# A change to a kernel

A Trainium2 kernel in raw Bass. Each change is traced through the code before it is run; then its result is given, and at the end why.

## The inputs

From the reference program:

~~~python
D_MODEL = 1024
BATCH = 1
SEQ = 512
DEPTH = 1
DEC_BATCH = 8
DEC_SEQ = 16
PAST_LEN = 256
CHUNK = 64
Q_BLOCK = 128
N_HEADS = 8
QK_HEAD_DIM = 64
V_HEAD_DIM = 2 * QK_HEAD_DIM
ATTN_WIDTH = N_HEADS * V_HEAD_DIM
D_RNN = 1024
N_RNN_BLOCKS = 8
RNN_BLOCK = D_RNN // N_RNN_BLOCKS
CONV_WIDTH = 4
RG_C = 8.0
N_GROUPS = 4
EXPERTS_PER_GROUP = 4
N_EXPERTS = N_GROUPS * EXPERTS_PER_GROUP
TOP_K_IN_GROUP = 2
D_EXPERT = 512
N_BRANCHES = 2
EPS = 1e-6
Q_COLS = N_HEADS * 2 * QK_HEAD_DIM
K_COLS = N_HEADS * 2 * QK_HEAD_DIM
V_COLS = ATTN_WIDTH
IN_WIDTH = Q_COLS + K_COLS + V_COLS + 2 * D_RNN + N_BRANCHES * D_MODEL
kernel_name = 'hybrid_diffattn_rglru_hmoe_stream_step'
~~~

The reference program's inputs, by name, type and shape:

~~~text
x_prompt: float32 [1, 512, 1024]
x_sample: float32 [8, 16, 1024]
cache_k: float32 [1, 8, 256, 8, 2, 64]
cache_v: float32 [1, 8, 256, 8, 128]
state_conv: float32 [1, 8, 3, 1024]
state_rnn: float32 [1, 8, 1024]
norm1_g: float32 [1, 1024]
w_in: float32 [1, 1024, 7168]
lambda_q1: float32 [1, 64]
lambda_k1: float32 [1, 64]
lambda_q2: float32 [1, 64]
lambda_k2: float32 [1, 64]
subln_g: float32 [1, 128]
w_attn_proj: float32 [1, 1024, 1024]
conv_w: float32 [1, 4, 1024]
conv_b: float32 [1, 1024]
w_rg_a: float32 [1, 8, 128, 128]
b_rg_a: float32 [1, 1024]
w_rg_i: float32 [1, 8, 128, 128]
b_rg_i: float32 [1, 1024]
rg_lambda: float32 [1, 1024]
w_rnn_proj: float32 [1, 1024, 1024]
b_gate: float32 [1, 2048]
w_out: float32 [1, 1024, 1024]
norm2_g: float32 [1, 1024]
w_group: float32 [1, 1024, 4]
b_group: float32 [1, 4]
w_router: float32 [1, 1024, 16]
b_router: float32 [1, 16]
w1: float32 [1, 16, 1024, 512]
w3: float32 [1, 16, 1024, 512]
w2: float32 [1, 16, 512, 1024]
final_norm_g: float32 [1024]
~~~

## The kernel

This version passes the check below. Parts that the changes do not touch are left out, as marked.

~~~python
from contextlib import ExitStack
import numpy as np
import concourse.bass as bass
from concourse import mybir
F32 = mybir.dt.float32
I32 = mybir.dt.int32
ACT = mybir.ActivationFunctionType
ALU = mybir.AluOpType
AX = mybir.AxisListType
P = 128
D = 1024
KT = D // P
SEQ, NS, DS, PAST = 512, 8, 16, 256
NQ = SEQ // P
TOK = SEQ + NS * DS
TT = TOK // P
# ... lines 17 to 20 left out
NE = NG * EG
FE = 512
# ... lines 23 to 28 left out
NSEL = 2 * TOK
OVMAX = (NSEL - NE) // P
NBLK = NE + OVMAX
CREDIT = 1
# ... lines 33 to 37 left out
K_ID, K_ONE, K_TRI, K_SEL, K_M0, K_M1, K_MASKQ, K_MASKV, K_IND, K_MST, K_EID, K_BLK, K_TOK = (
    0, 128, 256, 384, 448, 449, 450, 578, 642, 898, 1026, 1042, 1051)
NK = K_TOK + TT
# ... lines 41 to 61 left out
class Chain:
    def __init__(self, eng, sem, start=0):
        self.eng, self.sem, self.base, self.n = eng, sem, start, 0
    def at(self, base):
        self.base, self.n = base, 0
    def __call__(self, ins):
        self.n += 1
        ins.then_inc(self.sem, 1)
        self.eng.wait_ge(self.sem, self.base + self.n)
def build(nc, A, O):
    top = ExitStack()
    with top:
        def sb(name, shape, dt=F32, ctx=top):
            return ctx.enter_context(nc.sbuf_tensor(name, shape, dt))
        def sem(name):
            return top.enter_context(nc.semaphore(name))
        bank = [top.enter_context(nc.psum_tensor(f"bank{i}", [P, 512], F32)) for i in range(8)]
        cst = sb("cst", [P, NK])
        ident = cst[:, K_ID:K_ID + P]
# ... lines 81 to 86 left out
        eps_t = sb("eps_t", [P, 1])
        xn2_d = nc.dram_tensor("xn2_scratch", (TOK, D), F32, kind="Internal").ap()
        idx_d = nc.dram_tensor("block_tokens", (NBLK * P, 1), I32, kind="Internal").ap()
        y_d = nc.dram_tensor("block_outputs", (NBLK * P, D), F32, kind="Internal").ap()
# ... lines 91 to 115 left out
        with nc.Block() as block:
            @block.sync
            def _(sp_):
                sp_.dma_start(cst[:, :], A["shape_constants"]).then_inc(cst_in, 16)
# ... lines 120 to 129 left out
                for i, n in enumerate(("lambda_q1", "lambda_k1", "lambda_q2", "lambda_k2")):
                    sp_.dma_start(lvec[:, i, :], A[n].to_broadcast([P, DH])).then_inc(lam_in, 16)
                sp_.dma_start(subln[:, :], A["subln_g"].rearrange("l d -> d l")).then_inc(lam_in, 16)
                sp_.wait_ge(zidx_set, 1)
                sp_.dma_start(idx_d.rearrange("(b p) o -> b (p o)", p=P), zidx[:, :]).then_inc(idx_zeroed, 16)
                sp_.wait_ge(idx_zeroed, 16)
            @block.gpsimd
            def _(pool):
# ... lines 138 to 140 left out
                for b in range(NE, NBLK):
                    pool.dma_start(y_d[b * P:(b + 1) * P, :], zero[:, :]).then_inc(y_zeroed, 16)
                pool.wait_ge(y_zeroed, 16 * OVMAX)
            @block.scalar
            def _(act):
# ... lines 146 to 151 left out
                nc.scalar.activation(ss1[:, 1, :], ss1[:, 0, :], ACT.Sqrt, scale=1.0 / D,
                                     bias=eps_t[:, 0:1]).then_inc(roots1, 1)
# ... lines 154 to 158 left out
            def _(dve):
                chain = Chain(dve, dve1)
                nc.vector.memset(eps_t[:, :], EPS).then_inc(eps_set, 1)
# ... lines 162 to 288 left out
        def wait_unit(eng, h, name):
            eng.wait_ge(pr_done, h * NU + (UNITS.index(name) + 1))
        with nc.Block() as block:
            @block.sync
            def _(sp_):
# ... lines 294 to 307 left out
                def store_kv(h, par):
                    sp_.wait_ge(pr_dve, CREDIT + h * len(ON_DVE) + TT)
                    for j, n in enumerate(("k", "v")):
# ... lines 311 to 315 left out
                        sp_.dma_start(outp[:, :, bass.ds(h * P, P)], kvt[par][:, 0:NQ, j, :]).then_inc(kv_stored[par], 16)
                        sp_.dma_start(outs[:, bass.ds(h * P, P)], kvt[par][:, NQ, j, :]).then_inc(kv_stored[par], 16)
# ... lines 318 to 342 left out
            def _(pe):
# ... lines 344 to 396 left out
                with pe.Fori(0, H // 2) as i:
                    for par in range(2):
                        h = i * 2 + par
                        pe.wait_ge(w_in[par], i * 80 + 80)
                        for t in range(TT):
                            ring_wait(h, par, f"kv{t}")
                            for k in range(KT):
                                mm = nc.tensor.matmul(unit_bank(f"kv{t}")[:, 0:2 * P], xnT[:, k, t * P:(t + 1) * P],
                                                      wb[par][:, k, 1:3, :], start=(k == 0), stop=(k == KT - 1))
# ... lines 406 to 408 left out
                        for n, ts in enumerate(((0, 1), (2, 3), (4,))):
                            ring_wait(h, par, f"kT{n}")
                            pe.wait_ge(pr_dve, CREDIT + h * len(ON_DVE) + (ts[-1] + 1))
                            for t in ts:
                                mm = nc.tensor.transpose(unit_bank(f"kT{n}")[:, (t % 2) * P:(t % 2 + 1) * P],
                                                         kvt[par][:, t, 0, :], ident)
                            mm.then_inc(pr_done, 1)
                        pe.wait_ge(kc_in, h * 16 + 16)
                        for u in range(4):
                            turn_wait(h, par, u)
                            for n in range(4):
                                mm = nc.tensor.transpose(tbank(par, u)[:, n * P:(n + 1) * P],
                                                         kc[:, 4 * u + n, :], ident)
# ... lines 422 to 424 left out
                        for g in range(2):
# ... lines 426 to 428 left out
                            nc.tensor.matmul(bank[3 + g][:, KNEW:SKEYS], cst[0:NS, K_IND + g * P:K_IND + (g + 1) * P],
                                             cst[0:NS, K_MST:K_MST + P], start=False, stop=True)
# ... lines 431 to 476 left out
            def _(act):
                def softmax_exp(h, u, n):
                    act.wait_ge(max_ready, h * 5 + (u + 1))
                    for m in range(2):
                        ins = nc.scalar.activation(ebuf[u % 2][:, m, 0:n], bank[3 + m][:, 0:n], ACT.Exp,
                                                   bias=stat[:, u, 2 + m:3 + m], scale=SCALE,
                                                   accum_out=stat[:, u, 4 + m:5 + m])
                    ins.then_inc(exp_done, 1)
                def turned(h, par, u, out, n):
                    act.wait_ge(pt_done, h * NT + (u + 1))
                    nc.scalar.activation(out, bank[5 + (par * NT + u) % 2][:, 0:n], ACT.Copy).then_inc(pt_out, 1)
                act.wait_ge(init2, 3)
                with act.Fori(0, H // 2) as i:
                    for par in range(2):
                        h = i * 2 + par
                        wait_unit(act, h, "q0")
                        nc.scalar.activation(qT[:, 0:HALF], unit_bank("q0")[:, 0:HALF], ACT.Copy).then_inc(pr_act, 1)
                        wait_unit(act, h, "q1")
                        qs = unit_bank("q1")[:, SEQ - HALF:HALF].rearrange("p (b q) -> p b q", q=DS)
                        for m in range(2):
                            rows = slice(m * DH, (m + 1) * DH)
                            nc.scalar.activation(qbd[rows, :, m, :], qs[rows], ACT.Copy)
                        nc.scalar.activation(qT[:, HALF:TOK], unit_bank("q1")[:, 0:HALF], ACT.Copy).then_inc(pr_act, 1)
                        for n, (c0, c1) in enumerate(((0, 256), (256, 512), (512, 640))):
                            wait_unit(act, h, f"kT{n}")
                            nc.scalar.activation(kT[:, c0:c1], unit_bank(f"kT{n}")[:, 0:c1 - c0], ACT.Copy) \
# ... lines 503 to 511 left out
                        nc.scalar.activation(gr[:, 0:HALF], unit_bank("gr0")[:, 0:HALF], ACT.Copy).then_inc(pr_act, 1)
# ... lines 513 to 515 left out
                        nc.scalar.activation(gr[:, HALF:TOK], unit_bank("gr1")[:, 0:HALF], ACT.Copy).then_inc(pr_act, 1)
# ... lines 517 to 519 left out
                        for name, out, c in (("ra0", thr, R_BA), ("ra1", thr, R_BA), ("ri0", thi, R_BI)):
                            wait_unit(act, h, name)
                            s = slice(HALF * int(name[2]), HALF * int(name[2]) + HALF)
                            nc.scalar.activation(out[:, s], unit_bank(name)[:, 0:HALF], ACT.Tanh,
                                                 bias=hcol[par][:, c:c + 1], scale=0.5).then_inc(pr_act, 1)
# ... lines 525 to 527 left out
                        nc.scalar.activation(thi[:, HALF:TOK], unit_bank("ri1")[:, 0:HALF], ACT.Tanh,
                                             bias=hcol[par][:, R_BI:R_BI + 1], scale=0.5).then_inc(pr_act, 1)
                        turned(h, par, 8, wT[1][:, 0:4 * P], 4 * P)
                        act.wait_ge(pr_act, CREDIT + h * len(ON_ACT) + len(ON_ACT))
                        nc.scalar.activation(ra[:, :], thr[:, :], ACT.Tanh, bias=hcol[par][:, C_SP2:C_SP2 + 1],
                                             scale=hcol[par][:, C_SP2:C_SP2 + 1]).then_inc(decay, 1)
                        act.wait_ge(gcube, h + 1)
                        nc.scalar.activation(gw[:, :], gw[:, :], ACT.Tanh, scale=GELU_C).then_inc(gtanh, 1)
# ... lines 536 to 538 left out
                        nc.scalar.activation(oms[:, NQ:2 * NQ], oms[:, 0:NQ], ACT.Sqrt, scale=1.0 / DV,
                                             bias=eps_t[:, 0:1]).then_inc(roots2, 1)
            @block.vector
            def _(dve):
                chain = Chain(dve, dve2)
                def row_max(h, u, n):
                    for m in range(2):
                        ins = nc.vector.tensor_reduce(stat[:, u, m:m + 1], bank[3 + m][:, 0:n], AX.X, ALU.max)
# ... lines 547 to 559 left out
                with dve.Fori(0, H // 2) as i:
                    for par in range(2):
# ... lines 562 to 582 left out
                        for g in range(2):
                            ins = nc.vector.tensor_scalar(selc[:, g, :], cst[:, K_SEL:K_SEL + 64],
# ... lines 585 to 602 left out
                        nc.vector.tensor_scalar(stc[:, bass.ds(h, 1), 0:3], xpad[:, SEQ:SEQ + 3]
                                                .rearrange("p (o c) -> p o c", o=1), 1.0, None, ALU.mult)
                        nc.vector.tensor_scalar(stc[:, bass.ds(h, 1), 3:27].rearrange("p o (b w) -> p (o b) w", w=3),
                                                spad[:, :, DS:DS + 3], 1.0, None, ALU.mult)
                        dve.wait_ge(os_done, h + 1)
                        nc.vector.tensor_scalar(oTs[:, bass.ds(h, 1), :], bank[7][:, 0:P]
# ... lines 609 to 626 left out
                        ins = nc.vector.tensor_tensor(oraw[:, :, :], bank[7][:, :].rearrange("p (t c) -> p t c", c=DV),
                                                      stat[:, 1:5, 6:7].to_broadcast([P, NQ, DV]), ALU.mult)
# ... lines 629 to 631 left out
                        nc.vector.tensor_reduce(oms[:, 0:NQ], osq[:, :, :], AX.X, ALU.add).then_inc(ms_ready, 1)
# ... lines 633 to 646 left out
                        nc.vector.tensor_scalar(stc[:, bass.ds(h, 1), 27:28], rh[:, SEQ - 1:SEQ]
                                                .rearrange("p (o c) -> p o c", o=1), 1.0, None, ALU.mult)
                        nc.vector.tensor_scalar(
                            stc[:, bass.ds(h, 1), 28:36],
# ... lines 651 to 654 left out
                        nc.vector.scalar_tensor_tensor(
                            yT[:, bass.ds(h, 1), :], rh[:, :].rearrange("p (o c) -> p o c", o=1), 0.5,
# ... lines 657 to 659 left out
                        nc.vector.tensor_tensor(
                            on[:, bass.ds(h, 1), :, :].rearrange("p o t c -> p (o t) c"), oraw[:, :, :],
                            oms[:, 2 * NQ:3 * NQ].rearrange("p (t o) -> p t o", o=1).to_broadcast([P, NQ, DV]),
# ... lines 663 to 665 left out
            def _(pool):
                for s in (pr_act, pr_dve, pt_out, exp_done, op_out, rnn_done, *kv_stored):
                    pool.sem_inc(s, CREDIT)
# ... lines 669 to 674 left out
def build_rest(nc, A, O, v):
    top, mid, bank, cst, ident, ones = (v[n] for n in ("top", "mid", "bank", "cst", "ident", "ones"))
    sb, sem, eps_t, pcol, subln = (v[n] for n in ("sb", "sem", "eps_t", "pcol", "subln"))
    xnT, yT, on, oTs, stc = (v[n] for n in ("xnT", "yT", "on", "oTs", "stc"))
    xn2_d, idx_d, y_d, xp, xs = (v[n] for n in ("xn2_d", "idx_d", "y_d", "xp", "xs"))
    def sbr(name, shape, ctx, dt=F32):
        return ctx.enter_context(nc.sbuf_tensor(name, shape, dt, side="right"))
    x2 = sbr("x2", [P, TT, D], top)
    late = ExitStack()
    mT = sbr("mT", [P, KT, TOK], late)
    wo = sbr("wo", [P, KT, D], late)
    st3 = ExitStack()
    attnT = sb("attnT", [P, KT, TOK], ctx=st3)
    wm = [sb(f"wm{i}", [P, KT, 4, P], ctx=st3) for i in range(2)]
# ... lines 689 to 692 left out
    srow2 = sb("srow2", [P, D], ctx=st3)
# ... lines 694 to 702 left out
    gate0 = 5 * D
    with nc.Block() as block:
        @block.sync
        def _(sp_):
            def load(n, par):
                for j, src in enumerate((w_cols[:, :, bass.ds(gate0 + n * P, P)],
                                         A["w_attn_proj"][0].rearrange("(k p) n -> p k n", p=P)[:, :, bass.ds(n * P, P)],
                                         w_cols[:, :, bass.ds(gate0 + D + n * P, P)],
                                         A["w_rnn_proj"][0].rearrange("(k p) n -> p k n", p=P)[:, :, bass.ds(n * P, P)])):
                    sp_.dma_start(wm[par][:, :, j, :], src).then_inc(wm_in[par], 16)
                sp_.dma_start(gcol[par][:, :], pcol[:, bass.ds(n, 1), R_GA:R_GR + 1]
# ... lines 714 to 719 left out
            with sp_.Fori(0, KT // 2 - 1) as i:
# ... lines 721 to 725 left out
            for dst, r0, r1 in ((O["new_conv_prompt"][0, 0], 0, 3),
                                (O["new_conv_sample"][0].rearrange("b w d -> (b w) d"), 3, 27),
                                (O["new_rnn_prompt"][0], 27, 28), (O["new_rnn_sample"][0], 28, 36)):
                sp_.dma_start(dst, srow2[r0:r1, :]).then_inc(st_stored, 16)
            sp_.wait_ge(st_stored, 64)
        @block.tensor
        def _(pe):
# ... lines 733 to 736 left out
            for g in range(2):
                for k in range(4):
                    mm = nc.tensor.transpose(bank[2 + g][:, k * P:(k + 1) * P], stc[:, 4 * g + k, :], ident)
                mm.then_inc(oms_done, 1)
            for h in range(H):
# ... lines 742 to 745 left out
                for t in range(NQ):
                    mm = nc.tensor.transpose(bank[4 + h % 4][:, t * P:(t + 1) * P], on[:, h, t, :], ident)
# ... lines 748 to 751 left out
            with pe.Fori(0, KT // 2) as i:
                for par in range(2):
                    n = i * 2 + par
                    pe.wait_ge(wm_in[par], i * 80 + 80)
                    for j, kind in enumerate(KINDS):
# ... lines 757 to 761 left out
                        for half in range(2):
                            for k in range(KT):
                                mm = nc.tensor.matmul(bank[2 * j + half][:, 0:HALF], wm[par][:, k, j, :],
                                                      src[:, k, half * HALF:(half + 1) * HALF],
                                                      start=(k == 0), stop=(k == KT - 1))
                            mm.then_inc(mg_done, 1)
        @block.gpsimd
        def _(pool):
            for s in (mg_act, mg_dve, merged):
                pool.sem_inc(s, CREDIT)
        @block.scalar
        def _(act):
            for g in range(2):
                act.wait_ge(oms_done, g + 1)
                nc.scalar.activation(tg[:, g, 0:512], bank[g][:, :], ACT.Sqrt, scale=1.0 / DV,
                                     bias=eps_t[:, 0:1]).then_inc(oroot, 1)
            for h in range(H):
# ... lines 779 to 781 left out
                nc.scalar.activation(attnT[:, h, 0:SEQ], bank[4 + h % 4][:, :], ACT.Copy,
                                     scale=subln[:, 0:1]).then_inc(at_out, 1)
            act.wait_ge(os_norm, 2)
            with act.Fori(0, KT // 2) as i:
                for par in range(2):
# ... lines 787 to 789 left out
                    for j, kind in enumerate(KINDS):
                        for half in range(2):
# ... lines 792 to 794 left out
                            nc.scalar.activation(tg[:, j // 2, half * HALF:(half + 1) * HALF],
                                                 bank[2 * j + half][:, 0:HALF], ACT.Tanh,
                                                 bias=gcol[par][:, j // 2:j // 2 + 1], scale=0.5).then_inc(mg_act, 1)
        @block.vector
        def _(dve):
# ... lines 800 to 812 left out
            with dve.Fori(0, KT // 2) as i:
                for par in range(2):
                    n = i * 2 + par
                    for j, kind in enumerate(KINDS):
                        if kind[0] == "g":
                            continue
                        dst = m1 if kind[0] == "a" else m2
                        for half in range(2):
                            s = slice(half * HALF, (half + 1) * HALF)
                            dve.wait_ge(mg_done, n * NM + (2 * j + half + 1))
                            dve.wait_ge(mg_act, CREDIT + n * 4 + (2 * (j // 2) + half + 1))
                            nc.vector.scalar_tensor_tensor(dst[:, s], tg[:, j // 2, s], 1.0,
                                                           bank[2 * j + half][:, 0:HALF], ALU.add, ALU.mult) \
                                .then_inc(mg_dve, 1)
                    dve.wait_ge(mg_dve, CREDIT + n * 4 + 4)
                    nc.vector.tensor_tensor(mT[:, bass.ds(n, 1), :], m1[:, :].rearrange("p (o c) -> p o c", o=1),
                                            m2[:, :].rearrange("p (o c) -> p o c", o=1), ALU.add).then_inc(merged, 1)
    st3.close()
    mid.close()
    w13 = [sb(f"w13_{i}", [P, 2, KT, FE]) for i in range(2)]
# ... lines 833 to 839 stand in the diff
    w3s = A["w3"][0].rearrange("e (k p) f -> e p k f", p=P)
    w2s = A["w2"][0].rearrange("e (k p) n -> e p k n", p=P)
    def load13(eng, e, par, s):
        for j, src in enumerate((w1s, w3s)):
            eng.dma_start(w13[par][:, j, :, :], src[bass.ds(e, 1)].rearrange("o p k f -> p (o k) f")).then_inc(s, 16)
    def load2(eng, e, par, s):
        eng.dma_start(w2b[par][:, :, :], w2s[bass.ds(e, 1)].rearrange("o p k n -> p (o k) n")).then_inc(s, 16)
    st4 = ExitStack()
    g2 = sb("g2", [P, D], ctx=st4)
    xn2 = [sb(f"xn2_{i}", [P, D], ctx=st4) for i in range(2)]
    xn2T = sb("xn2T", [P, KT, P], ctx=st4)
    sq4 = sb("sq4", [P, 512], ctx=st4)
    wr = sb("wr", [P, KT, NG + NE], ctx=st4)
    rb = sb("rb", [P, NG + NE], ctx=st4)
    lg = sb("lg", [P, TT, NG + NE], ctx=st4)
    ss4 = sb("ss4", [P, 4, TT], ctx=st4)
    sm = sb("sm", [P, TT, 64], ctx=st4)
# ... lines 857 to 865 stand in the diff
    xn2_stored = [sem(f"xn2_stored{i}") for i in range(2)]
    x2t_done, x2t_out, rt_done, rt_out = sem("x2t_done"), sem("x2t_out"), sem("rt_done"), sem("rt_out")
    gl_ready, ge_ready, ranks_done, oh_ready = sem("gl_ready"), sem("ge_ready"), sem("ranks_done"), sem("oh_ready")
    slots_ready, scattered, dve4, act4 = sem("slots_ready"), sem("scattered"), sem("dve4"), sem("act4")
    with nc.Block() as block:
        @block.sync
        def _(sp_):
            sp_.dma_start(g2[:, :], A["norm2_g"].to_broadcast([P, D])).then_inc(r_in, 16)
            sp_.dma_start(wr[:, :, 0:NG], A["w_group"][0].rearrange("(k p) n -> p k n", p=P)).then_inc(r_in, 16)
            sp_.dma_start(wr[:, :, NG:], A["w_router"][0].rearrange("(k p) n -> p k n", p=P)).then_inc(r_in, 16)
            sp_.dma_start(rb[:, 0:NG], A["b_group"].to_broadcast([P, NG])).then_inc(r_in, 16)
            sp_.dma_start(rb[:, NG:], A["b_router"].to_broadcast([P, NE])).then_inc(r_in, 16)
            for e in range(2):
                load13(sp_, e, e, w13_in[e])
                load2(sp_, e, e, w2_in[e])
            for t in range(TT):
                sp_.wait_ge(xn2_ready, t + 1)
                sp_.dma_start(xn2_d[t * P:(t + 1) * P, :], xn2[t % 2][:, :]).then_inc(xn2_stored[t % 2], 16)
            sp_.wait_ge(xn2_stored[0], 48)
            sp_.wait_ge(xn2_stored[1], 32)
        @block.gpsimd
        def _(pool):
            pool.wait_ge(slots_ready, 1)
            for t in range(TT):
                for k in range(2):
                    pool.indirect_dma_start(idx_d, bass.IndirectOffsetOnAxis(ap=slot[:, k, t:t + 1], axis=0),
# ... lines 892 to 894 left out
        def _(pe):
            pe.wait_ge(x2_in, 16 * TT)
            pe.wait_ge(wo_in, 16)
            def route(t):
# ... lines 899 to 901 left out
                for half in range(2):
                    for k in range(4):
                        c = (4 * half + k) * P
                        mm = nc.tensor.transpose(bank[4 + half][:, k * P:(k + 1) * P], xn2[t % 2][:, c:c + P], ident)
                    mm.then_inc(x2t_done, 1)
                pe.wait_ge(x2t_out, 2 * t + 2)
                for k in range(KT):
                    mm = nc.tensor.matmul(bank[6][:, t * 32:t * 32 + NG + NE], xn2T[:, k, :], wr[:, k, :],
                                          start=(k == 0), stop=(k == KT - 1))
                mm.then_inc(rt_done, 1)
            pe.wait_ge(r_in, 80)
            for t in range(TT):
                for half in range(2):
# ... lines 915 to 917 left out
                    for k in range(KT):
                        mm = nc.tensor.matmul(bank[u % 4][:, :], mT[:, k, t * P:(t + 1) * P],
                                              wo[:, k, half * 512:(half + 1) * 512],
                                              start=(k == 0), stop=(k == KT - 1))
# ... lines 922 to 926 left out
            for t in range(TT):
                for s in range(t + 1):
                    nc.tensor.matmul(bank[7][:, t * NE:(t + 1) * NE], ones if s < t else cst[:, K_TRI:K_TRI + P],
# ... lines 930 to 935 left out
        def _(act):
            for t in range(TT):
# ... lines 938 to 950 left out
                nc.scalar.activation(ss4[:, 3, t:t + 1], ss4[:, 2, t:t + 1], ACT.Sqrt, scale=1.0 / D,
                                     bias=eps_t[:, 0:1]).then_inc(root4, 1)
# ... lines 953 to 955 left out
                nc.scalar.activation(xn2T[:, 0:4, :].rearrange("p k q -> p (k q)"), bank[4][:, :], ACT.Copy) \
                    .then_inc(x2t_out, 1)
                act.wait_ge(x2t_done, 2 * t + 2)
                nc.scalar.activation(xn2T[:, 4:8, :].rearrange("p k q -> p (k q)"), bank[5][:, :], ACT.Copy) \
# ... lines 960 to 963 left out
        def _(dve):
# ... lines 965 to 980 left out
            chain(nc.vector.tensor_tensor(
                lg[:, :, :], bank[6][:, 0:TT * 32].rearrange("p (t c) -> p t c", c=32)[:, :, 0:NG + NE],
                rb[:, :].rearrange("p (o c) -> p o c", o=1).to_broadcast([P, TT, NG + NE]), ALU.add))
            def col(i, n=1):
                return sm[:, :, i:i + n]
            def tt(out, a, b, op):
                chain(nc.vector.tensor_tensor(out, a, b, op))
# ... lines 988 to 992 left out
            def first_max(src, top_, hot, t0):
                chain(nc.vector.tensor_reduce(top_, src, AX.X, ALU.max))
                tt(hot, src, top_.to_broadcast([P, TT, 4]), ALU.is_equal)
                seen = col(t0)
                ts(seen, hot[:, :, 0:1], -1.0, 1.0, ALU.mult, ALU.add)
                for j in range(1, 4):
                    tt(hot[:, :, j:j + 1], hot[:, :, j:j + 1], seen, ALU.mult)
                    if j < 3:
                        tt(seen, seen, hot[:, :, j:j + 1], ALU.subtract)
# ... lines 1002 to 1004 left out
            tt(col(0, 4), lg[:, :, 0:NG], gmax.to_broadcast([P, TT, 4]), ALU.subtract)
            tt(ein, lg[:, :, NG:NG + EG], ghot[:, :, 0:1].to_broadcast([P, TT, EG]), ALU.mult)
            for g in range(1, NG):
                tt(col(48, 4), lg[:, :, NG + g * EG:NG + (g + 1) * EG],
                   ghot[:, :, g:g + 1].to_broadcast([P, TT, EG]), ALU.mult)
                tt(ein, ein, col(48, 4), ALU.add)
            first_max(ein, e1, f1, 18)
            ts(col(48, 4), f1, -1.0, 1.0, ALU.mult, ALU.add)
            tt(em, ein, col(48, 4), ALU.mult)
            ts(col(52, 4), f1, -BIG, None, ALU.mult)
            tt(em, em, col(52, 4), ALU.add)
            first_max(em, e2, f2, 19)
            nc.vector.tensor_tensor(col(4), e2, e1, ALU.subtract).then_inc(gl_ready, 1)
            for g in range(NG):
                for k, f in enumerate((f1, f2)):
                    ins = nc.vector.tensor_tensor(oh[:, k, :, g * EG:(g + 1) * EG], f,
                                                  ghot[:, :, g:g + 1].to_broadcast([P, TT, EG]), ALU.mult)
# ... lines 1022 to 1024 left out
            chain(nc.vector.tensor_reduce(col(56), col(8, 4), AX.X, ALU.add))
            ts(col(57), col(12), 1.0, None, ALU.add)
            tt(col(56), col(56), col(57), ALU.mult)
            chain(nc.vector.reciprocal(col(58), col(56)))
            ts(wgt[:, 0, :], sm[:, :, 58], 1.0, None, ALU.mult)
            tt(wgt[:, 1, :], sm[:, :, 58], sm[:, :, 12], ALU.mult)
            dve.wait_ge(ranks_done, 1)
            cnt, ov, pre, tmp = (ex[:, i, :] for i in range(4))
            chain(nc.vector.tensor_copy(cnt, bank[7][:, TT * NE:(TT + 1) * NE]))
            ts(ov, cnt, float(P), None, ALU.is_gt)
            for j in range(2, TT):
                ts(tmp, cnt, float(j * P), None, ALU.is_gt)
                tt(ov, ov, tmp, ALU.add)
            a, b = ex[:, 4, :], ex[:, 5, :]
            chain(nc.vector.tensor_copy(a, ov))
            for d in (1, 2, 4, 8):
                chain(nc.vector.tensor_copy(b[:, 0:d], a[:, 0:d]))
                tt(b[:, d:], a[:, d:], a[:, 0:NE - d], ALU.add)
                a, b = b, a
            tt(pre, a, ov, ALU.subtract)
            incl = a
            r, q, z = rk[:, 0, :, :], rk[:, 1, :, :], rk[:, 2, :, :]
            chain(nc.vector.tensor_copy(r, bank[7][:, 0:TT * NE].rearrange("p (t e) -> p t e", e=NE)))
            ts(q, r, float(P), None, ALU.is_ge)
            for j in range(2, TT):
                ts(z, r, float(j * P), None, ALU.is_ge)
                tt(q, q, z, ALU.add)
            chain(nc.vector.scalar_tensor_tensor(r, q, -float(P), r, ALU.mult, ALU.add))
            ts(z, q, 0.0, None, ALU.is_gt)
            ts(tmp, pre, float(NE - 1), None, ALU.add)
            tt(tmp, tmp, cst[:, K_EID:K_EID + NE], ALU.subtract)
            def per_expert(x):
                return x.rearrange("p (o e) -> p o e", o=1).to_broadcast([P, TT, NE])
            tt(q, q, per_expert(tmp), ALU.add)
            tt(q, q, z, ALU.mult)
            tt(q, q, per_expert(cst[:, K_EID:K_EID + NE]), ALU.add)
            chain(nc.vector.scalar_tensor_tensor(r, q, float(P), r, ALU.mult, ALU.add))
            for k in range(2):
# ... lines 1063 to 1097 stand in the diff
            self.h_done = sem(f"{tag}_h_done")
            self.th_ready = sem(f"{tag}_th_ready")
            self.s_ready = sem(f"{tag}_s_ready")
            self.gg_ready = sem(f"{tag}_gg_ready")
            self.ht_done = sem(f"{tag}_ht_done")
            self.ht_out = sem(f"{tag}_ht_out")
# ... lines 1104 to 1114 stand in the diff
        pe.wait_ge(S.xt_dve, CREDIT + e)
# ... lines 1116 to 1323 stand in the diff
    sq6 = sb("sq6", [P, D], ctx=st6)
    yo = [sb(f"yo{i}", [P, D], ctx=st6) for i in range(2)]
    ss6 = sb("ss6", [P, 3, TT], ctx=st6)
    yg_in = [sem(f"yg_in{i}") for i in range(2)]
    yo_stored = [sem(f"yo_stored{i}") for i in range(2)]
    x3_ready, sq6_ready, root6, yo_ready, dve6 = sem("x3_ready"), sem("sq6_ready"), sem("root6"), sem("yo_ready"), sem("dve6")
    yp = O["y_prompt"].rearrange("b (t p) d -> p (b t) d", p=P)
    ysm = O["y_sample"].rearrange("b s d -> (b s) d")
    with nc.Block() as block:
        @block.gpsimd
        def _(pool):
            for t in range(TT):
                if t >= 2:
                    pool.wait_ge(x3_ready, t - 1)
                for k in range(2):
                    pool.indirect_dma_start(yg[t % 2][:, k, :], None, y_d,
                                            bass.IndirectOffsetOnAxis(ap=slot[:, k, t:t + 1], axis=0)) \
                        .then_inc(yg_in[t % 2], 16)
        @block.vector
        def _(dve):
# ... lines 1344 to 1361 left out
        def _(act):
            for t in range(TT):
# ... lines 1364 to 1367 left out
                nc.scalar.activation(ss6[:, 1, t:t + 1], ss6[:, 0, t:t + 1], ACT.Sqrt, scale=1.0 / D,
                                     bias=eps_t[:, 0:1]).then_inc(root6, 1)
        @block.sync
        def _(sp_):
            sp_.wait_ge(gf_in, 16)
# ... lines 1373 to 1382 left out
_OUTS = [("y_prompt", (1, SEQ, D)), ("y_sample", (NS, DS, D)),
         ("new_k_prompt", (1, 1, SEQ, H, 2, DH)), ("new_v_prompt", (1, 1, SEQ, H, DV)),
         ("new_conv_prompt", (1, 1, CW - 1, D)), ("new_rnn_prompt", (1, 1, D)),
         ("new_k_sample", (1, NS, DS, H, 2, DH)), ("new_v_sample", (1, NS, DS, H, DV)),
         ("new_conv_sample", (1, NS, CW - 1, D)), ("new_rnn_sample", (1, NS, D))]
# ... lines 1388 to 1399 left out
~~~

## The check

Each version is built for the chip and then run in the instruction-level simulator with its race detector on. The run must end, and the outputs must be finite and agree with the reference within bounds. A version can fail by a data race, a semaphore race, a deadlock, NaN or inf, wrong values, a read of memory that it has not written, or a refusal by the build. The simulator fills memory that was never written with NaN and refuses most reads of bytes that still belong to an earlier tile.

## Change 1, to the kernel above

~~~diff
--- before.py
+++ after.py
@@ -833,7 +833,8 @@
     w2b = [sb(f"w2_{i}", [P, FE // P, D]) for i in range(2)]
     wgt = sb("wgt", [P, 2, TT])
     slot = sb("slot", [P, 2, TT], I32)
-    ovn = sb("ovn", [1, 16], I32)
+    ovc = sb("ovc", [1, NE], I32)
+    ovp = sb("ovp", [1, NE + 1], I32)
     w13_in = [sem(f"w13_in{i}") for i in range(2)]
     w2_in = [sem(f"w2_in{i}") for i in range(2)]
     w1s = A["w1"][0].rearrange("e (k p) f -> e p k f", p=P)
@@ -857,9 +858,6 @@
     oh = sb("oh", [P, 3, TT, NE], ctx=st4)
     rk = sb("rk", [P, 3, TT, NE], ctx=st4)
     ex = sb("ex", [P, 8, NE], ctx=st4)
-    ob = sb("ob", [1, OVMAX, NE], ctx=st4)
-    ovtmp = sb("ovtmp", [1, OVMAX, NE], ctx=st4)
-    obs = sb("obs", [1, 16], ctx=st4)
     toki = sb("toki", [P, TT], I32, ctx=st4)
     r_in, mo_done, x2_ready = sem("r_in"), sem("mo_done"), sem("x2_ready")
     ss_ready, root4, rec4, xn2_ready = sem("ss_ready"), sem("root4"), sem("rec4"), sem("xn2_ready")
@@ -1063,35 +1061,33 @@
                 tt(z, r, oh[:, k, :, :], ALU.mult)
                 chain(nc.vector.tensor_reduce(col(60 + k), z, AX.X, ALU.add))
                 chain(nc.vector.tensor_copy(slot[:, k, :], sm[:, :, 60 + k]))
-            ebc = [x[0:1].rearrange("p (o e) -> p o e", o=1).to_broadcast([1, OVMAX, NE])
-                   for x in (pre, incl, cst[:, K_EID:K_EID + NE])]
-            blk = cst[0:1, K_BLK:K_BLK + OVMAX].rearrange("p (b o) -> p b o", o=1).to_broadcast([1, OVMAX, NE])
-            tt(ob[:, :, :], blk, ebc[0], ALU.is_ge)
-            tt(ob[:, :, :], ob[:, :, :], ebc[2], ALU.mult)
-            chain(nc.vector.tensor_copy(ovtmp[:, :, :], ob[:, :, :]))
-            tt(ob[:, :, :], blk, ebc[1], ALU.is_lt)
-            tt(ob[:, :, :], ob[:, :, :], ovtmp[:, :, :], ALU.mult)
-            chain(nc.vector.memset(obs[:, :], 0.0))
-            chain(nc.vector.tensor_reduce(obs[:, 0:OVMAX], ob[:, :, :], AX.X, ALU.add))
-            chain(nc.vector.tensor_copy(obs[:, 15:16], incl[0:1, NE - 1:NE]))
-            chain(nc.vector.tensor_copy(ovn[:, :], obs[:, :]))
+            chain(nc.vector.tensor_copy(ovc[:, :], ov[0:1]))
+            chain(nc.vector.tensor_copy(ovp[:, 0:NE], pre[0:1]))
+            chain(nc.vector.tensor_copy(ovp[:, NE:], incl[0:1, NE - 1:NE]))
             chain(nc.vector.tensor_copy(toki[:, :], cst[:, K_TOK:K_TOK + TT]))
-            nc.vector.memset(obs[:, 0:1], 0.0).then_inc(slots_ready, 1)
+            nc.vector.memset(ex[:, 7, :], 0.0).then_inc(slots_ready, 1)
     st4.close()
     late.close()
     gf = sb("gf", [P, D])
     st5 = ExitStack()
-    idxt = [sb(f"idxt{i}", [P, 1], I32, ctx=st5) for i in range(2)]
-    xg = [sbr(f"xg{i}", [P, D], st5) for i in range(2)]
-    xeT = [sbr(f"xeT{i}", [P, KT, P], st5) for i in range(2)]
-    th = sbr("th", [P, FE], st5)
-    gg = [sbr(f"gg{i}", [P, FE], st5) for i in range(2)]
-    hT = sbr("hT", [P, FE], st5)
-    ysb = [sbr(f"ysb{i}", [P, D], st5) for i in range(2)]
-    gf_in, gate_set, held = sem("gf_in"), sem("gate_set"), sem("held")
+    gf_in = sem("gf_in")
+    passed = sem("passed")
+    held = [sem("held_ex"), sem("held_ov")]
+    gate_set = sem("gate_set")
     gate = sb("gate", [P, 4], ctx=st5)
-    class Sems:
+    class Blocks:
         def __init__(self, tag, pars):
+            self.pars = pars
+            self.idx = [sb(f"{tag}_idx{i}", [P, 1], I32, ctx=st5) for i in range(pars)]
+            self.xg = [sbr(f"{tag}_xg{i}", [P, D], st5) for i in range(pars)]
+            self.xeT = [sbr(f"{tag}_xeT{i}", [P, KT, P], st5) for i in range(pars)]
+            self.th = sbr(f"{tag}_th", [P, FE], st5)
+            self.gg = [sbr(f"{tag}_gg{i}", [P, FE], st5) for i in range(pars)]
+            self.hT = sbr(f"{tag}_hT", [P, FE], st5)
+            self.y = [sbr(f"{tag}_y{i}", [P, D], st5) for i in range(pars)]
+            self.idx_in = [sem(f"{tag}_idx_in{i}") for i in range(pars)]
+            self.xg_in = [sem(f"{tag}_xg_in{i}") for i in range(pars)]
+            self.y_stored = [sem(f"{tag}_y_stored{i}") for i in range(pars)]
             self.xt_done = sem(f"{tag}_xt_done")
             self.xt_act = sem(f"{tag}_xt_act")
             self.xt_dve = sem(f"{tag}_xt_dve")
@@ -1104,11 +1100,7 @@
             self.y_done = sem(f"{tag}_y_done")
             self.y_act = sem(f"{tag}_y_act")
             self.y_dve = sem(f"{tag}_y_dve")
-            self.idx_in = [sem(f"{tag}_idx_in{i}") for i in range(pars)]
-            self.xg_in = [sem(f"{tag}_xg_in{i}") for i in range(pars)]
-            self.y_stored = [sem(f"{tag}_y_stored{i}") for i in range(pars)]
-    M, V = Sems("ex", 2), Sems("ov", 1)
-    ov_w_in = sem("ov_w_in")
+    M, V = Blocks("ex", 2), Blocks("ov", 1)
     def pe_turn(pe, S, e, i, par):
         pe.wait_ge(S.xg_in[par], i * 16 + 16)
         pe.wait_ge(S.xt_act, CREDIT + e)
@@ -1116,208 +1108,202 @@
         for half in range(2):
             for k in range(4):
                 c = (4 * half + k) * P
-                mm = nc.tensor.transpose(bank[half][:, k * P:(k + 1) * P], xg[par][:, c:c + P], ident)
+                mm = nc.tensor.transpose(bank[half][:, k * P:(k + 1) * P], S.xg[par][:, c:c + P], ident)
         mm.then_inc(S.xt_done, 1)
-    def pe_up(pe, S, e, i, par, w_sem, w_val):
-        pe.wait_ge(w_sem, w_val)
+    def pe_up(pe, S, e, i, par, wp):
         pe.wait_ge(S.gg_ready, CREDIT + e)
         pe.wait_ge(S.xt_act, CREDIT + e + 1)
         pe.wait_ge(S.xt_dve, CREDIT + e + 1)
         for j in range(2):
             for k in range(KT):
-                mm = nc.tensor.matmul(bank[2 + j][:, :], xeT[par][:, k, :], w13[par][:, j, k, :],
+                mm = nc.tensor.matmul(bank[2 + j][:, :], S.xeT[par][:, k, :], w13[wp][:, j, k, :],
                                       start=(k == 0), stop=(k == KT - 1))
         mm.then_inc(S.h_done, 1)
-    def pe_down(pe, S, e, par, w_sem, w_val):
+    def pe_turn_h(pe, S, e, par):
         pe.wait_ge(S.gg_ready, CREDIT + e + 1)
         for k in range(FE // P):
-            mm = nc.tensor.transpose(bank[4][:, k * P:(k + 1) * P], gg[par][:, k * P:(k + 1) * P], ident)
+            mm = nc.tensor.transpose(bank[4][:, k * P:(k + 1) * P], S.gg[par][:, k * P:(k + 1) * P], ident)
         mm.then_inc(S.ht_done, 1)
-        pe.wait_ge(w_sem, w_val)
+    def pe_down(pe, S, e, wp):
         pe.wait_ge(S.y_act, CREDIT + e)
         pe.wait_ge(S.y_dve, CREDIT + e)
         pe.wait_ge(S.ht_out, e + 1)
         for half in range(2):
             for k in range(FE // P):
-                mm = nc.tensor.matmul(bank[5 + half][:, :], hT[:, k * P:(k + 1) * P],
-                                      w2b[par][:, k, half * 512:(half + 1) * 512],
+                mm = nc.tensor.matmul(bank[5 + half][:, :], S.hT[:, k * P:(k + 1) * P],
+                                      w2b[wp][:, k, half * 512:(half + 1) * 512],
                                       start=(k == 0), stop=(k == FE // P - 1))
         mm.then_inc(S.y_done, 1)
-    def act_turn(act, S, e, par):
+    def act_up(act, S, e, par):
         act.wait_ge(S.xt_done, CREDIT + e + 1)
-        nc.scalar.activation(xeT[par][:, 0:4, :].rearrange("p k q -> p (k q)"), bank[0][:, :], ACT.Copy) \
+        nc.scalar.activation(S.xeT[par][:, 0:4, :].rearrange("p k q -> p (k q)"), bank[0][:, :], ACT.Copy) \
             .then_inc(S.xt_act, 1)
-    def act_up(act, S, e, par):
         act.wait_ge(S.h_done, e + 1)
         act.wait_ge(S.s_ready, CREDIT + e)
-        nc.scalar.activation(th[:, :], bank[2][:, :], ACT.Tanh, scale=0.5).then_inc(S.th_ready, 1)
+        nc.scalar.activation(S.th[:, :], bank[2][:, :], ACT.Tanh, scale=0.5).then_inc(S.th_ready, 1)
     def act_down(act, S, e, i, par, row0):
         act.wait_ge(S.ht_done, e + 1)
-        nc.scalar.activation(hT[:, :], bank[4][:, :], ACT.Copy).then_inc(S.ht_out, 1)
+        nc.scalar.activation(S.hT[:, :], bank[4][:, :], ACT.Copy).then_inc(S.ht_out, 1)
         act.wait_ge(S.y_stored[par], CREDIT + i * 16)
         act.wait_ge(S.y_done, CREDIT + e + 1)
-        nc.scalar.activation(ysb[par][:, 0:512], bank[5][:, :], ACT.Copy).then_inc(S.y_act, 1)
+        nc.scalar.activation(S.y[par][:, 0:512], bank[5][:, :], ACT.Copy).then_inc(S.y_act, 1)
         act.wait_ge(S.y_act, CREDIT + e + 1)
         act.wait_ge(S.y_dve, CREDIT + e + 1)
-        act.dma_start(y_d[bass.ds(row0, P), :], ysb[par][:, :]).then_inc(S.y_stored[par], 16)
-    def dve_turn(dve, S, e, par):
+        act.dma_start(y_d[bass.ds(row0, P), :], S.y[par][:, :]).then_inc(S.y_stored[par], 16)
+    def dve_up(dve, S, e, par):
         dve.wait_ge(S.xt_done, CREDIT + e + 1)
-        nc.vector.tensor_copy(xeT[par][:, 4:8, :].rearrange("p k q -> p (k q)"), bank[1][:, :]).then_inc(S.xt_dve, 1)
-    def dve_up(dve, S, e, par):
+        nc.vector.tensor_copy(S.xeT[par][:, 4:8, :].rearrange("p k q -> p (k q)"), bank[1][:, :]) \
+            .then_inc(S.xt_dve, 1)
         dve.wait_ge(S.th_ready, e + 1)
-        nc.vector.scalar_tensor_tensor(gg[par][:, :], th[:, :], 1.0, bank[2][:, :], ALU.add, ALU.mult) \
+        nc.vector.scalar_tensor_tensor(S.gg[par][:, :], S.th[:, :], 1.0, bank[2][:, :], ALU.add, ALU.mult) \
             .then_inc(S.s_ready, 1)
         dve.wait_ge(S.s_ready, CREDIT + e + 1)
-        nc.vector.scalar_tensor_tensor(gg[par][:, :], gg[par][:, :], 0.5, bank[3][:, :], ALU.mult, ALU.mult) \
+        nc.vector.scalar_tensor_tensor(S.gg[par][:, :], S.gg[par][:, :], 0.5, bank[3][:, :], ALU.mult, ALU.mult) \
             .then_inc(S.gg_ready, 1)
     def dve_down(dve, S, e, i, par):
         dve.wait_ge(S.y_stored[par], CREDIT + i * 16)
         dve.wait_ge(S.y_done, CREDIT + e + 1)
-        nc.vector.tensor_copy(ysb[par][:, 512:D], bank[6][:, :]).then_inc(S.y_dve, 1)
-    def overflow_blocks(eng):
-        return eng.value_load(ovn[0:1, 15:16], min_val=0, max_val=OVMAX)
+        nc.vector.tensor_copy(S.y[par][:, 512:D], bank[6][:, :]).then_inc(S.y_dve, 1)
+    def each_overflow(eng, e, step):
+        n = eng.value_load(ovc[0:1, bass.ds(e, 1)], min_val=0, max_val=TT - 1)
+        with eng.If(n > 0):
+            first = eng.value_load(ovp[0:1, bass.ds(e, 1)], min_val=0, max_val=OVMAX - 1)
+            end = eng.value_load(ovp[0:1, bass.ds(e + 1, 1)], min_val=0, max_val=OVMAX)
+            with eng.Fori(first, end) as j:
+                step(j)
+    def all_overflow(eng):
+        return eng.value_load(ovp[0:1, NE:NE + 1], min_val=0, max_val=OVMAX)
     with nc.Block() as block:
         @block.sync
         def _(sp_):
-            def load_idx(row0, par, s):
-                sp_.dma_start(idxt[par][:, :], idx_d[bass.ds(row0, P), :]).then_inc(s, 16)
+            def load_idx(row0, dst, s):
+                sp_.dma_start(dst[:, :], idx_d[bass.ds(row0, P), :]).then_inc(s, 16)
+            def load_overflow_idx(j):
+                sp_.wait_ge(V.xt_done, CREDIT + j)
+                load_idx(j * P + NE * P, V.idx[0], V.idx_in[0])
+            for e in range(2):
+                load_idx(e * P, M.idx[e], M.idx_in[e])
             sp_.dma_start(gf[:, :], A["final_norm_g"].rearrange("(o d) -> o d", o=1).to_broadcast([P, D])) \
                 .then_inc(gf_in, 16)
-            for e in range(2):
-                load_idx(e * P, e, M.idx_in[e])
+            each_overflow(sp_, 0, load_overflow_idx)
             with sp_.Fori(0, NE // 2 - 1) as i:
                 for par in range(2):
                     e = i * 2 + (2 + par)
                     sp_.wait_ge(M.xg_in[par], i * 16 + 16)
-                    load_idx(e * P, par, M.idx_in[par])
-                    sp_.wait_ge(M.h_done, i * 2 + (1 + par))
+                    load_idx(e * P, M.idx[par], M.idx_in[par])
+                    each_overflow(sp_, i * 2 + (1 + par), load_overflow_idx)
+                    sp_.wait_ge(passed, i * 2 + (1 + par))
                     load13(sp_, e, par, w13_in[par])
                     sp_.wait_ge(M.y_done, CREDIT + i * 2 + (1 + par))
                     load2(sp_, e, par, w2_in[par])
-            n = overflow_blocks(sp_)
-            with sp_.If(n > 0):
-                sp_.wait_ge(M.y_done, CREDIT + NE)
-                with sp_.Fori(0, n) as j:
-                    e = sp_.value_load(ovn[0:1, bass.ds(j, 1)], min_val=0, max_val=NE - 1)
-                    sp_.wait_ge(V.y_done, CREDIT + j)
-                    load13(sp_, e, 0, ov_w_in)
-                    load2(sp_, e, 0, ov_w_in)
-                    load_idx(j * P + NE * P, 0, V.idx_in[0])
+            each_overflow(sp_, NE - 1, load_overflow_idx)
         @block.gpsimd
         def _(pool):
-            def hold_waits(n):
-                pool.wait_ge(held, CREDIT + n)
-                nc.gpsimd.tensor_tensor(gate[:, 1:2], gate[:, 0:1], gate[:, 0:1], ALU.add).then_inc(held, 1)
             for S in (M, V):
                 for s in (S.xt_act, S.xt_dve, S.gg_ready, S.s_ready, S.y_act, S.y_dve, S.xt_done, S.y_done,
                           *S.y_stored):
                     pool.sem_inc(s, CREDIT)
-            pool.sem_inc(held, CREDIT)
+            for s in held:
+                pool.sem_inc(s, CREDIT)
             nc.gpsimd.memset(gate[:, 0:1], 0.0).then_inc(gate_set, 1)
             pool.wait_ge(gate_set, 1)
-            def gather(S, e, i, par):
-                pool.wait_ge(S.xt_done, CREDIT + e)
-                pool.wait_ge(S.idx_in[par], i * 16 + 16)
-                hold_waits(e + (NE - 2))
-                pool.indirect_dma_start(xg[par][:, :], None, xn2_d,
-                                        bass.IndirectOffsetOnAxis(ap=idxt[par][:, 0:1], axis=0)) \
+            def gather(S, par):
+                pool.indirect_dma_start(S.xg[par][:, :], None, xn2_d,
+                                        bass.IndirectOffsetOnAxis(ap=S.idx[par][:, 0:1], axis=0)) \
                     .then_inc(S.xg_in[par], 16)
+            def hold_waits(s, n):
+                pool.wait_ge(held[s], CREDIT + n)
+                nc.gpsimd.tensor_tensor(gate[:, s + 1:s + 2], gate[:, 0:1], gate[:, 0:1], ALU.add) \
+                    .then_inc(held[s], 1)
+            def gather_overflow(j):
+                pool.wait_ge(V.xt_done, CREDIT + j)
+                pool.wait_ge(V.idx_in[0], j * 16 + 16)
+                hold_waits(1, j)
+                gather(V, 0)
             for e in range(2):
                 pool.wait_ge(M.idx_in[e], 16)
-                pool.indirect_dma_start(xg[e][:, :], None, xn2_d,
-                                        bass.IndirectOffsetOnAxis(ap=idxt[e][:, 0:1], axis=0)) \
-                    .then_inc(M.xg_in[e], 16)
+                gather(M, e)
             with pool.Fori(0, NE // 2 - 1) as i:
                 for par in range(2):
+                    each_overflow(pool, i * 2 + par, gather_overflow)
                     pool.wait_ge(M.xt_done, CREDIT + i * 2 + (1 + par))
                     pool.wait_ge(M.idx_in[par], i * 16 + 32)
-                    hold_waits(i * 2 + par)
-                    pool.indirect_dma_start(xg[par][:, :], None, xn2_d,
-                                            bass.IndirectOffsetOnAxis(ap=idxt[par][:, 0:1], axis=0)) \
-                        .then_inc(M.xg_in[par], 16)
-            n = overflow_blocks(pool)
-            with pool.If(n > 0):
-                pool.wait_ge(M.xt_done, CREDIT + NE)
-                with pool.Fori(0, n) as j:
-                    gather(V, j, j, 0)
+                    hold_waits(0, i * 2 + par)
+                    gather(M, par)
+            for e in (NE - 2, NE - 1):
+                each_overflow(pool, e, gather_overflow)
         @block.tensor
         def _(pe):
-            for e in range(2):
-                pe_turn(pe, M, e, 0, e)
-                pe_up(pe, M, e, 0, e, w13_in[e], 32)
-                if e:
-                    pe_down(pe, M, 0, 0, w2_in[0], 16)
+            def up(e, i, par):
+                pe_turn(pe, M, e, i, par)
+                pe.wait_ge(w13_in[par], i * 32 + 32)
+                pe_up(pe, M, e, i, par, par)
+                def overflow(j):
+                    pe.wait_ge(w2_in[par], i * 16 + 16)
+                    pe.wait_ge(M.gg_ready, CREDIT + e + 1)
+                    pe.wait_ge(M.y_act, e - 1 + CREDIT)
+                    pe.wait_ge(M.y_dve, e - 1 + CREDIT)
+                    pe_turn(pe, V, j, j, 0)
+                    pe_up(pe, V, j, j, 0, par)
+                    pe_turn_h(pe, V, j, 0)
+                    pe_down(pe, V, j, par)
+                    pe.wait_ge(V.y_act, CREDIT + j + 1)
+                    pe.wait_ge(V.y_dve, CREDIT + j + 1)
+                each_overflow(pe, e, overflow)
+                nc.tensor.matmul(bank[7][:, 0:2], ident, cst[:, 0:2], start=True, stop=True).then_inc(passed, 1)
+            def down(e, i, par):
+                pe_turn_h(pe, M, e, par)
+                pe.wait_ge(w2_in[par], i * 16 + 16)
+                pe_down(pe, M, e, par)
+            up(0, 0, 0)
+            up(1, 0, 1)
+            down(0, 0, 0)
             with pe.Fori(1, NE // 2) as i:
-                for par in range(2):
-                    e = i * 2 + par
-                    pe_turn(pe, M, e, i, par)
-                    pe_up(pe, M, e, i, par, w13_in[par], i * 32 + 32)
-                    if par:
-                        pe_down(pe, M, i * 2, 0, w2_in[0], i * 16 + 16)
-                    else:
-                        pe_down(pe, M, i * 2 - 1, 1, w2_in[1], i * 16)
-            pe_down(pe, M, NE - 1, 1, w2_in[1], 16 * (NE // 2))
-            n = overflow_blocks(pe)
-            with pe.If(n > 0):
-                for s in (M.gg_ready, M.y_act, M.y_dve, M.xt_act, M.xt_dve):
-                    pe.wait_ge(s, CREDIT + NE)
-                with pe.Fori(0, n) as j:
-                    pe_turn(pe, V, j, j, 0)
-                    pe_up(pe, V, j, j, 0, ov_w_in, j * 48 + 48)
-                    pe_down(pe, V, j, 0, ov_w_in, j * 48 + 48)
+                up(i * 2, i, 0)
+                down(i * 2 - 1, i - 1, 1)
+                up(i * 2 + 1, i, 1)
+                down(i * 2, i, 0)
+            down(NE - 1, NE // 2 - 1, 1)
         @block.scalar
         def _(act):
-            for e in range(2):
-                act_turn(act, M, e, e)
-                act_up(act, M, e, e)
-                if e:
-                    act_down(act, M, 0, 0, 0, 0)
+            def up(e, par):
+                act_up(act, M, e, par)
+                def overflow(j):
+                    act_up(act, V, j, 0)
+                    act_down(act, V, j, j, 0, j * P + NE * P)
+                each_overflow(act, e, overflow)
+            up(0, 0)
+            up(1, 1)
+            act_down(act, M, 0, 0, 0, 0)
             with act.Fori(1, NE // 2) as i:
-                for par in range(2):
-                    e = i * 2 + par
-                    act_turn(act, M, e, par)
-                    act_up(act, M, e, par)
-                    if par:
-                        act_down(act, M, i * 2, i, 0, i * (2 * P))
-                    else:
-                        act_down(act, M, i * 2 - 1, i - 1, 1, i * (2 * P) - P)
+                up(i * 2, 0)
+                act_down(act, M, i * 2 - 1, i - 1, 1, i * (2 * P) - P)
+                up(i * 2 + 1, 1)
+                act_down(act, M, i * 2, i, 0, i * (2 * P))
             act_down(act, M, NE - 1, NE // 2 - 1, 1, (NE - 1) * P)
             for s in M.y_stored:
                 act.wait_ge(s, CREDIT + 16 * (NE // 2))
-            n = overflow_blocks(act)
+            n = all_overflow(act)
             with act.If(n > 0):
-                act.wait_ge(M.s_ready, CREDIT + NE)
-                with act.Fori(0, n) as j:
-                    act_turn(act, V, j, 0)
-                    act_up(act, V, j, 0)
-                    act_down(act, V, j, j, 0, j * P + NE * P)
                 act.wait_ge(V.y_stored[0], CREDIT + n * 16)
-                nc.scalar.activation(gate[:, 2:3], eps_t[:, 0:1], ACT.Copy)
+                nc.scalar.activation(gate[:, 3:4], eps_t[:, 0:1], ACT.Copy)
         @block.vector
         def _(dve):
-            for e in range(2):
-                dve_turn(dve, M, e, e)
-                dve_up(dve, M, e, e)
-                if e:
-                    dve_down(dve, M, 0, 0, 0)
-            with dve.Fori(1, NE // 2) as i:
-                for par in range(2):
-                    e = i * 2 + par
-                    dve_turn(dve, M, e, par)
-                    dve_up(dve, M, e, par)
-                    if par:
-                        dve_down(dve, M, i * 2, i, 0)
-                    else:
-                        dve_down(dve, M, i * 2 - 1, i - 1, 1)
-            dve_down(dve, M, NE - 1, NE // 2 - 1, 1)
-            n = overflow_blocks(dve)
-            with dve.If(n > 0):
-                for s in M.y_stored:
-                    dve.wait_ge(s, CREDIT + 16 * (NE // 2))
-                with dve.Fori(0, n) as j:
-                    dve_turn(dve, V, j, 0)
+            def up(e, par):
+                dve_up(dve, M, e, par)
+                def overflow(j):
                     dve_up(dve, V, j, 0)
                     dve_down(dve, V, j, j, 0)
+                each_overflow(dve, e, overflow)
+            up(0, 0)
+            up(1, 1)
+            dve_down(dve, M, 0, 0, 0)
+            with dve.Fori(1, NE // 2) as i:
+                up(i * 2, 0)
+                dve_down(dve, M, i * 2 - 1, i - 1, 1)
+                up(i * 2 + 1, 1)
+                dve_down(dve, M, i * 2, i, 0)
+            dve_down(dve, M, NE - 1, NE // 2 - 1, 1)
     st5.close()
     st6 = ExitStack()
     yg = [sb(f"yg{i}", [P, 2, D], ctx=st6) for i in range(2)]
~~~

### Trace

1. The hunks in order:
- Hunk 1: `ovn` goes; `ovc` [1,16] and `ovp` [1,17], both int32, come.
- Hunk 2: `ob`, `ovtmp`, `obs` go.
- Hunk 3, routing: the block-to-expert table is replaced by copies of `ov`, `pre` and the last `incl`; the final memset moves to `ex[:, 7, :]`.
- Hunk 3, buffers: `Blocks` gives "ex" two sets and "ov" one set of idx, xg, xeT, gg, y, with one th and hT each. `held` becomes two semaphores, `passed` is new, `ov_w_in` goes.
- Hunk 3, schedule: overflow blocks run inside each expert's turn on its loaded weights, instead of after all experts with reloaded weights. Banks 0-6 are shared by M and V; bank 7 takes a small matmul.

2. Are `ovc` and `ovp` written with the right numbers? `ov`, `pre` are `ex[:,1]`, `ex[:,2]`; later lines write only `tmp` (`ex[:,3]`) and `rk`. The scan swaps a and b four times, so `incl` is `ex[:,4]`. TOK = 640, so an expert holds at most 640 rows and `ov` is at most 4 = TT-1. NSEL = 1280 and OVMAX = 1264//128 = 9. `ovp[e+1]` is `pre[e]+ov[e]`, and entry 16 is the total. Each copy is chained, and the engines read them in a later Block. The slot arithmetic gives block 15+pre+q for q>0, that is NE+pre+(q-1), equal to the row `j * P + NE * P` for j from `first`. Agreed.

3. Can an index leave its buffer? `e+1` is at most 16, inside 17 columns. The If keeps `first` at most 8, and j is at most 8, so the last row block is 24 of 25. The gate columns are 1 and 2 on Pool and 3 on ScalarE, inside 4.

4. Space. The V set adds 4096+4096+2048+2048+2048+4096 = 18432 bytes, making 51200 in st5 on the right. The preceding st4 phase holds mT 20480 and wo 32768 on the right beside the same w13 and w2b, plus g2, xn2 and xn2T (16384) on the left. Both late and st4 close first, so st5 plus gf (55296) is less than the 69632 that these items alone take. It fits.

5. Is a weight buffer overwritten early? For e=2, `load13` waits `passed` >= 1, raised by the matmul issued after expert 0's overflow. `load2` waits `M.y_done` >= 2 (credit plus down(0)), which follows overflow(0) on PE. The Trainium skill states that matmuls start and complete in program order, so both counts cover the earlier reads. Middle trip i=3, par=1: e=9, `passed` >= 8 means expert 7 is past, and w13[1] held 7. Last trip i=6, par=1: e=15, `passed` >= 14 means expert 13 is past. Closed for all trips.

6. The reading waits: expert 2 has i=1, `w13_in[0]` >= 64 and `w2_in[0]` >= 32, after two loads of 32 and of 16. down(2i-1, i-1, 1) asks i*16, right for its i-th load. Closed.

7. Does V's use of a PSUM bank meet a reader of M?
- Banks 0, 1: M's `pe_up` waited `xt_act` and `xt_dve` at e+1; V's own `pe_up` waits V's before M's next turn.
- Banks 2, 3: overflow waits `M.gg_ready` at CREDIT+e+1, after the DVE has read both banks, and that follows the tanh. V's reads are closed by `pe_turn_h`'s `V.gg_ready`.
- Bank 4: down(e-2) waited `M.ht_out`, so its reader is done; `pe_down` of V waits `V.ht_out`.
- Banks 5, 6: before up(e), downs 0..e-2 were issued, e-1 evacuations. `M.y_act, e - 1 + CREDIT` asks exactly these. At the end V waits `y_act` and `y_dve` at j+1.
For e=0 the wait is for 0, met at once, and nothing has used the banks in this block.

8. The new matmul into bank 7: `ident` as stationary and `cst[:, 0:2]` as moving, both F32 in SBUF, output F32 within one bank. Only PE touches bank 7 in this block, and it is never read there. Repeated writes by one engine in order with start=True. Legal.

9. SBUF in V, single buffered. `idx[0]` for j is loaded after `V.xt_done` >= CREDIT+j, which follows `xg_in` of gather j-1, so its index reads are over. `xg[0]` is rewritten after the same count. `xeT[0]` is written after `xt_done` of j, behind `pe_up` j-1 in PE order. `th` waits `s_ready`; `gg[0]` is rewritten after `h_done` of j, behind the transposes of j-1; `hT` is rewritten after `ht_done` of j, behind `pe_down` j-1. `y[0]` waits `y_stored` at CREDIT + j*16. Since j ascends over all experts from 0, every V count is j-based and continuous.

10. M's double buffers: e+2 in `gg`, `xeT` comes after down(e) and up(e) on PE. The gather of e+2 waits `M.xt_done` at CREDIT+e+1; Pool trip i=0, par=0: idx_in[0] >= 32 and `xt_done` >= 2, so the transposes of expert 0 are over. Sync reloads `M.idx[par]` after `xg_in` at i*16+16. Ordered.

11. Does the interleaving deadlock? Sync: overflow(0); then per trip idx(e+2), overflow(e+1), passed e+1, load13(e+2), y_done for e, load2(e+2). Pool: overflow(e), gather e+2. PE: up0, up1, down0, up2, down1, up3, down2. With two blocks in expert 1, sync stands in trip (0,0) until PE turns the first. PE needs gather V, which Pool reaches after overflow(0) and gather M 2; that needs idx 2, loaded before overflow(1) in the same trip. Expert 2's overflow needs load13(2) and load2(2), both issued in the earlier trip (0,0). The last: overflow(15) needs load2(15), which waits down(13), before up(15). overflow(14) is issued before the wait on passed 14. No cycle.

12. ScalarE and VectorE follow the same order: up0, up1, down0, then up(2i), down(2i-1), up(2i+1), down(2i), with overflow inside up. In V, `act_up` then `act_down` matches turn, up, turn_h, down. `y_stored` waits match: M at i*16 per parity, V at j*16. No opposite order.

13. Pool's gate: held[0] is asked CREDIT+n for n = 0..13, incremented once per gather after the first two; held[1] is asked CREDIT+j and incremented once per block. Each has one incrementer after the credit, and the next wait covers it. Is a semaphore met by mixed increments? `idx_in`, `xg_in` have one DMA in flight each; the w13 pair is waited at its full total. The Trainium skill's warning on shared DMA semaphores is therefore kept.

14. The end of the block: ScalarE waits `M.y_stored` at CREDIT+128 and, if the total is over 0, `V.y_stored` at CREDIT+16n. Every block's store is complete before the gathers from `y_d`.

15. Weighing: no fault was found. The riskiest access is V's matmul into banks 5 and 6 in the middle of M's pipeline; `pe.wait_ge(M.y_act, e - 1 + CREDIT)` and its `y_dve` twin close it. What remains open is the builder's handling of a loop with a register start and of the number of registers, which the printed lines do not settle. The forecast is a pass.

Verdict before the run: it passes the check (chance of passing: 85 in 100).

### Result

The version passed the check.

## Why change 1 passed

A near version deadlocked:

~~~text
DeadlockException: Deadlock detected!
simulate(): machine quiescent with 7 timeline(s) still parked — deadlock:
  Core 0: PE waits for PL, PL waits for SP, SP waits for PE.
  The program has branches, so an instruction said to be still to come may never run.
  Core 0: PE is stuck at I-4277 (RegisterAlu, just before kernel.py:1111): ov_xg_in0 (Sem221) is 0 and must be >= 16. PL I-3536 (DMACopy, kernel.py:1211) adds 16 on each pass of its loop, and PL is stuck in that loop at I-3608; 3 more instructions would add to it.
[cut]
~~~

From that version to this one:

~~~diff
--- before.py
+++ after.py
@@ -1186,4 +1186,5 @@
             sp_.dma_start(gf[:, :], A["final_norm_g"].rearrange("(o d) -> o d", o=1).to_broadcast([P, D])) \
                 .then_inc(gf_in, 16)
+            each_overflow(sp_, 0, load_overflow_idx)
             with sp_.Fori(0, NE // 2 - 1) as i:
                 for par in range(2):
@@ -1191,11 +1192,10 @@
                     sp_.wait_ge(M.xg_in[par], i * 16 + 16)
                     load_idx(e * P, M.idx[par], M.idx_in[par])
-                    each_overflow(sp_, i * 2 + par, load_overflow_idx)
+                    each_overflow(sp_, i * 2 + (1 + par), load_overflow_idx)
                     sp_.wait_ge(passed, i * 2 + (1 + par))
                     load13(sp_, e, par, w13_in[par])
                     sp_.wait_ge(M.y_done, CREDIT + i * 2 + (1 + par))
                     load2(sp_, e, par, w2_in[par])
-            for e in (NE - 2, NE - 1):
-                each_overflow(sp_, e, load_overflow_idx)
+            each_overflow(sp_, NE - 1, load_overflow_idx)
         @block.gpsimd
         def _(pool):
~~~

It could most easily break in the sync queue's order. PE runs `up(i * 2, i, 0)`, then `down(i * 2 - 1, i - 1, 1)`, so expert e+1's overflow blocks run before down(e). Sync waits for down(e) at `sp_.wait_ge(M.y_done, CREDIT + i * 2 + (1 + par))`, so it must first have loaded the overflow indices of e+1. `each_overflow(sp_, i * 2 + (1 + par), load_overflow_idx)` does this; the call for expert 0 stands before the loop, the one for NE - 1 after it.

The near version loaded overflow(e) in that trip. Sync then waited for down(e) while PE stood in overflow(e+1). The message fits: PE waits for `ov_xg_in0`, which is 0 and must be >= 16, Pool waits for SP, SP for PE. Since it is 0, no overflow gather had finished; likely the first overflowing expert was not 0, Pool stood at `V.idx_in[0]` and sync at `M.y_done`. The message names engines, not those two waits.

The rule comes from the code: each engine executes its waits in order, so a producer may not, before it has issued a load, wait for something its consumer does only after using that load. Expert 14 was caught too: its indices came after the wait for down(13), which PE issues after up(14). Which experts overflow is not printed.

On a chip. No chip run of this version is shown, and a pass in the simulator leaves that open.

The trace in hindsight. The forecast was right. Step 11 decided it: it lists sync as "overflow(e+1), passed e+1, load13(e+2), y_done for e, load2(e+2)" against PE's up1, down0, up2, and checks expert 14 and expert 15.

Step 2 is false in one clause: "later lines write only `tmp` (`ex[:,3]`) and `rk`". They also write `sm`, `slot`, `toki`, `ovc`, `ovp` and finally `ex[:, 7, :]`. None of these is `ov`, `pre` or `incl`, so its conclusion stands. Step 1 also puts under hunk 3 what the diff prints in its third, fourth and fifth hunks (`ov_w_in` goes in the fourth, the schedule changes in the fifth); nothing rests on that label.

The pass settles the doubt of step 15 about loops with a register start and register count, in the build and simulator only.

To carry over. When one engine loads indices for work that another engine nests inside a software-pipelined loop, compare both engines' order: the load for expert e+1 must precede any wait for a result the consumer produces only after working on e+1.
